# A change to a kernel

A Trainium2 kernel in raw Bass. Each change is traced through the code before it is run; then its result is given, and at the end why.

## The inputs

From the reference program:

~~~python
D_MODEL = 1024
BATCH = 1
SEQ = 128
DEPTH = 1
DEC_BATCH = 1
DEC_SEQ = 1024
PAST_LEN = 128
GRID_W = 64
NH = 4
DK = 128
DV = 256
D_A = NH * DV
CHUNK = 64
POOL_WINDOWS = (2, 4, 8, 16)
POOL_GROUP = 128
D_POOL = POOL_GROUP * len(POOL_WINDOWS)
D_FF = 2816
CONV_W = 3
EPS = 1e-6
IN_SIZES = (NH * DK, NH * DK, D_A, D_A, 2 * NH, 2 * NH, D_POOL, D_MODEL, D_MODEL)
IN_COLS = int(sum(IN_SIZES))
IN_SPLIT_POINTS = [int(s) for s in np.cumsum(IN_SIZES)[:-1]]
kernel_name = 'bidir_mlstm_pool_hybrid_diffusion_step'
_drawn_inputs = setup_inputs
def setup_inputs(seed: int = 0) -> dict:
    key = jax.random.key(seed)
    ks = jax.random.split(key, 32)
    nrm = lambda kk, shape, s: jax.random.normal(kk, shape, jnp.float32) * s
    gain = lambda kk, shape: 1.0 + 0.05 * jax.random.normal(kk, shape, jnp.float32)
    b_i = -1.0 + 0.1 * jax.random.normal(ks[10], (DEPTH, 2 * NH), jnp.float32)
    b_f = jnp.linspace(3.0, 6.0, 2 * NH, dtype=jnp.float32)[None, :] + 0.1 * jax.random.normal(ks[11], (DEPTH, 2 * NH), jnp.float32)
    return {
        'x_prompt': nrm(ks[0], (BATCH, SEQ, D_MODEL), 1.0),
        'x_sample': nrm(ks[1], (DEC_BATCH, DEC_SEQ, D_MODEL), 1.0),
        'state_C': nrm(ks[2], (DEC_BATCH, DEPTH, 2, NH, DK, DV), DK ** -0.5),
        'state_n': nrm(ks[3], (DEC_BATCH, DEPTH, 2, NH, DK), DK ** -0.5),
        'state_m': nrm(ks[4], (DEC_BATCH, DEPTH, 2, NH), 0.5),
        'c': nrm(ks[5], (DEC_BATCH, D_MODEL), 1.0),
        'c_ctx': nrm(ks[6], (D_MODEL,), 1.0),
        'w_ada': nrm(ks[7], (DEPTH, D_MODEL, 6 * D_MODEL), 0.5 * D_MODEL ** -0.5),
        'b_ada': nrm(ks[8], (DEPTH, 6 * D_MODEL), 0.02),
        'g_pre_mix': gain(ks[9], (DEPTH, D_MODEL)),
        'g_post_mix': gain(ks[12], (DEPTH, D_MODEL)),
        'g_pre_ffn': gain(ks[13], (DEPTH, D_MODEL)),
        'g_post_ffn': gain(ks[14], (DEPTH, D_MODEL)),
        'w_in': nrm(ks[15], (DEPTH, D_MODEL, IN_COLS), D_MODEL ** -0.5),
        'b_gates': jnp.concatenate([b_i, b_f], axis=-1),
        'g_head': gain(ks[16], (DEPTH, NH, DV)),
        'w_pool': nrm(ks[17], (DEPTH, len(POOL_WINDOWS), POOL_GROUP, POOL_GROUP), POOL_GROUP ** -0.5),
        'pool_scale': 1.0 + 0.1 * jax.random.normal(ks[18], (DEPTH, D_POOL), jnp.float32),
        'w_br_a': nrm(ks[19], (DEPTH, D_A, D_MODEL), D_A ** -0.5),
        'w_br_b': nrm(ks[20], (DEPTH, D_POOL, D_MODEL), D_POOL ** -0.5),
        'w_out': nrm(ks[21], (DEPTH, D_MODEL, D_MODEL), D_MODEL ** -0.5),
        'w_up': nrm(ks[22], (DEPTH, D_MODEL, 2 * D_FF), D_MODEL ** -0.5),
        'conv_w': nrm(ks[23], (DEPTH, CONV_W, 2 * D_FF), CONV_W ** -0.5),
        'conv_b': nrm(ks[24], (DEPTH, 2 * D_FF), 0.02),
        'w_down': nrm(ks[25], (DEPTH, D_FF, D_MODEL), D_FF ** -0.5),
    }
def setup_inputs(seed=0):
    import zlib
    import numpy as np
    out = dict(_drawn_inputs(seed))
    spreads = {}
    factors = {'state_C': 8.0,
     'state_n': 8.0,
     'state_m': 8.0,
     'g_post_mix': 3.6,
     'g_pre_ffn': 2.813,
     'g_post_ffn': 3.944,
     'g_head': 6.949,
     'conv_b': 7.567,
     'pool_scale': 2.842}
    for name, (base, spread) in spreads.items():
        noise = np.random.default_rng([zlib.crc32(name.encode()), seed]).standard_normal(out[name].shape)
        drawn = base * np.exp(spread * noise) if base else spread * noise
        out[name] = __import__('jax').numpy.asarray(drawn.astype(out[name].dtype))
    for name, factor in factors.items():
        out[name] = (out[name] * factor).astype(out[name].dtype)
    return out
~~~

## The kernel

This version passes the check below. Parts that the changes do not touch are left out, as marked.

~~~python
import numpy as np
import concourse.bass as bass
from concourse import mybir
F32 = mybir.dt.float32
F32R = mybir.dt.float32r
BF16 = mybir.dt.bfloat16
ALU = mybir.AluOpType
ACT = mybir.ActivationFunctionType
P = 128
DM = 1024
KD = DM // P
CTX = 128
LAT = 1024
T = CTX + LAT
NT = T // P
NB = 3
BW = T // NB
TB = BW // P
NH = 4
# ... lines 20 to 22 left out
DFF = 2816
NF = DFF // P
# ... lines 25 to 32 left out
GR = 36
# ... lines 34 to 75 left out
def build(nc, x_prompt, x_sample, state_C, state_n, state_m, c, c_ctx, w_ada, b_ada, g_pre_mix, g_post_mix,
# ... lines 77 to 79 left out
    NM = len(mains)
    SEG_P = SEG + NT * (NH - 1) + 3
    RS = 3
    LS = 5
# ... lines 84 to 87 left out
    S_OUT = S_YA + 8
    S_FF = S_OUT + 8
# ... lines 90 to 98 left out
    N_FF = len(raw_items)
# ... lines 100 to 122 left out
    U_YA = len(uses)
    Q_FF = 3 * (U_YA + 8)
    WO = 5
# ... lines 126 to 139 left out
    coefA2 = place("coefA2", [P, KD, 2])
# ... lines 141 to 147 left out
    H_hi = place("H_hi", [P, KD, T], F32R)
    H_lo = place("H_lo", [P, KD, T], F32R)
    ring_hi = place("ring_hi", [P, RS, 1024], F32R)
    ring_lo = place("ring_lo", [P, RS, 1024], F32R)
    raw = place("raw", [P, RS, 1024])
    R = base[0]
# ... lines 154 to 202 left out
    ld = place("ld", [P, LS, T], at=LD0)
# ... lines 204 to 208 left out
    X1 = place("X1", [P, NT, DM], at=SC0 + 16 * T)
    gtb1 = place("gtb1", [P, 2, DM], at=LD0)
    xld = place("xld", [P, 2, DM], at=LD0 + 8192)
    tsc2 = place("tsc2", [P, 2, BW], at=LD0 + 16 * T + 4096)
    acc = place("acc", [P, NT, DM], at=R)
# ... lines 214 to 218 left out
    x1ld = place("x1ld", [P, 2, DM], at=FF0 + 32 * T)
    gtb2 = place("gtb2", [P, 2, DM], at=FF0 + 40 * T)
    assert FF0 + 40 * T + 8192 <= nc.sbuf_usable_end
    ps = nc.alloc_psum_tensor("ps", [P, 8, 512], F32)
# ... lines 223 to 231 left out
    x1_dram = nc.dram_tensor("z_x1", (NT, P, DM), F32, kind="Internal").ap()
    S = lambda name: nc.alloc_semaphore(name)
# ... lines 234 to 237 left out
    xt_done, xt_free = S("xt_done"), S("xt_free")
    landed = [S(f"landed{i}") for i in range(RS)]
    hi_ready, lo_ready, ada_used = S("hi_ready"), S("lo_ready"), S("ada_used")
    done0, evac0 = S("done0"), S("evac0")
    done1, evac1 = S("done1"), S("evac1")
    done2, evac2 = S("done2"), S("evac2")
    act_seq, dve_seq, pool_seq = S("act_seq"), S("dve_seq"), S("pool_seq")
    vec_done, cond_done, ada0_done, coef1 = S("vec_done"), S("cond_done"), S("ada0_done"), S("coef1")
    ss_done, rt_done, x_scaled = S("ss_done"), S("rt_done"), S("x_scaled")
    t_done, tl_done = S("t_done"), S("tl_done")
    g_lf, g_ready, g_pe, g_tok = S("g_lf"), S("g_ready"), S("g_pe"), S("g_tok")
    ones_done = S("ones_done")
    attB = S("attB")
    attA, attX, attP, attN, attC = S("attA"), S("attX"), S("attP"), S("attN"), S("attC")
    c_in, c_out = S("c_in"), S("c_out")
    hss, hrt, hscaled = S("hss"), S("hrt"), S("hscaled")
    stored = [S("stored0"), S("stored1")]
    ld_in = [S(f"ld_in{i}") for i in range(LS)]
# ... lines 256 to 261 stand in the diff
    x1_ready, x1_stored = S("x1_ready"), [S("x1s0"), S("x1s1")]
    ss2, rt2, vv2 = S("ss2"), S("rt2"), S("vv2")
    acc_zero = S("acc_zero")
    conv_a, conv_g, gel, conv_v, fhi, f_ready = S("conv_a"), S("conv_g"), S("gel"), S("conv_v"), S("fhi"), S("f_ready")
    dve_ff, fin_ss, fin_rt, fin_m, fin_o = S("dve_ff"), S("fin_ss"), S("fin_rt"), S("fin_m"), S("fin_o")
    x1_in = [S("x1_in0"), S("x1_in1")]
    s_out = S("s_out")
    taps_done = S("taps_done")
    s_outn = [S("s_outA"), S("s_outB")]
# ... lines 271 to 289 left out
    def put_out(eng, t):
        eng.wait_ge(fin_o, t + 1)
        dst = y_prompt[0] if t == 0 else y_sample[0, (t - 1) * P:t * P, :]
        eng.dma_start(dst, acc[:, t, :]).then_inc(s_outn[t % 2], 16)
    def stage_order():
# ... lines 295 to 300 left out
                out.append((kind, idx))
            if kind == "u":
                out.append(("pool", idx))
        return out + [("hm", 2 * NH - 2), ("hm", 2 * NH - 1)]
    stage_no = {it: w for w, it in enumerate(stage_order())}
# ... lines 306 to 312 stand in the diff
    SPLIT_AT += [[S_OUT - 1, S_OUT, S_OUT + 1], [S_OUT + 2, S_OUT + 3], [S_OUT + 4, S_OUT + 5, S_OUT + 6]]
    def gate_rows(pe, coef, g0):
        pe.wait_ge(coef2, 1)
        for cond in range(2):
            if g0 + cond:
                pe.wait_ge(gtb_done, g0 + cond)
            for k in range(KD):
                mm = pe.matmul(ps[:, 6 + k // 4, (k % 4) * P:(k % 4 + 1) * P],
                               coef[:, k, cond:cond + 1].to_broadcast([P, P]), ident[:, :], start=True, stop=True)
            mm.then_inc(gtb_pe, 1)
    def vcol(col, i):
        return vT[:, col:col + 1] if i is None else vT[:, bass.ds(i * 4 + col, 1)]
    def evac_q(act, q0, dst, scale, exps, done, evac, ps_):
        for b in range(NB):
            act.wait_ge(done, q0 + b + 1)
            kw_ = {} if scale is None else {"scale": scale}
            act.activation(dst[:, b * BW:(b + 1) * BW], ps_[:, b, 0:BW], ACT.Copy, **kw_).then_inc(evac, 1)
            if b == 0:
                exps()
    def free_slot(eng, s):
        if s < RS:
            return
        if s - RS < S_BR:
            eng.wait_ge(done0, unit_done_q(s - RS))
        elif s - RS < S_YA:
            eng.wait_ge(done1, 3 * (s - RS - S_BR + 1))
        elif s < S_OUT:
            eng.wait_ge(done0, 3 * (U_YA + s - RS - S_YA + 1))
        elif s < S_OUT + WO:
            eng.wait_ge(done1, 3 * KD)
# ... lines 343 to 349 stand in the diff
            sp.dma_start(ident[:, :], consts[:, H_ID:H_ID + P]).then_inc(s_id, 16)
            def ada_load(g):
                for kh in range(2):
                    ks = slice(kh * KD // 2, (kh + 1) * KD // 2)
                    src = w_ada[0].rearrange("(k p) c -> p k c", p=P)[:, ks, g * 512:(g + 1) * 512]
                    sp.dma_start(adaw[:, g, ks, :], src).then_inc(ada_in[2 * g + kh], 16)
            def x_load(b):
                if b == 0:
                    sp.dma_start(X0[:, 0, :], x_prompt[0]).then_inc(s_x[0], 16)
                t0 = max(b * TB, 1)
                rows = x_sample[0, (t0 - 1) * P:((b + 1) * TB - 1) * P, :]
                sp.dma_start(X0[:, t0:(b + 1) * TB, :], rows.rearrange("(t p) d -> p t d", p=P)).then_inc(s_x[b], 16)
# ... lines 362 to 366 left out
            for v in vecA:
                n = v.shape[0] // P
                sp.dma_start(vecs[at:at + n, 0, :], v.rearrange("(r p) -> r p", p=P)).then_inc(s_vec, 16)
                at += n
            for j, o, v in ((1, 0, conv_w[0, 0]), (1, 44, conv_w[0, 1]), (2, 0, conv_w[0, 2]), (2, 44, conv_b[0])):
                sp.dma_start(vecs[o:o + 44, j, :], v.rearrange("(r p) -> r p", p=P)).then_inc(s_vec, 16)
# ... lines 373 to 377 left out
            sp.dma_start(stage[1][:, 0:8 * P], consts[:, H_SEL:H_SEL + 8 * P]).then_inc(s_cst, 16)
            sp.dma_start(mask32[:, :], consts[:, H_MASK:H_MASK + 2 * P]).then_inc(s_cst, 16)
            for n, it in enumerate(raw_items):
                if n >= RS:
                    prev = raw_items[n - RS]
                    if prev[0] == "ada":
                        sp.wait_ge(ada_used, prev[1] + 1)
                    else:
                        sp.wait_ge(lo_ready, prev[1] + 1)
# ... lines 387 to 391 left out
                sp.dma_start(dst, src).then_inc(landed[n % RS], 16)
            def ff_load(j, i, src, by_tile):
                n0 = N_FF + j
                sp.wait_ge(lo_ready, lin(S_FF + j - RS + 1, 12, i))
# ... lines 396 to 398 left out
                sp.dma_start(dst, src).then_inc(landed[n0 % RS], 16)
# ... lines 400 to 409 left out
            with sp.Fori(0, (NC - 1) // 2) as i:
                for cc in range(2):
                    for j in range(4):
                        ff_load(4 + 6 * cc + j, i, up_src(2 + 2 * cc + j // 2, i, j % 2), True)
                    for j in range(2):
# ... lines 415 to 420 stand in the diff
            sp.wait_ge(s_out, 32)
        @block.gpsimd
        def _(pool):
            rr = reset[:, :].rearrange("p (t s) -> p t s", s=P)
            fills = ((reset[:, :], 1.0), (rr[0:4, :, 0:1], 0.0), (rr[32:36, :, P - 1:P], 0.0), (gbias[:, :], 0.0),
                     (m0t[:, :], 0.0), (mprev[:, :], 0.0))
            for n, (out, value) in enumerate(fills):
# ... lines 428 to 439 left out
            pool.dma_start(nm[0].rearrange("(r c) -> r c", c=1), Gt[4][0:4, CTX - 1:CTX]).then_inc(s_out, 16)
            pool.dma_start(nm[1].rearrange("(r c) -> r c", c=1), Gt[4][32:36, 0:1]).then_inc(s_out, 16)
            for h in range(NH):
                if h:
                    pool.wait_ge(attN, 18 * h)
# ... lines 445 to 447 left out
                pool.wait_ge(attC, 18 * h + 2)
                for d in range(2):
                    pool.dma_start(new_C[0, 0, d, h], Cctx[:, d, 0:DV]).then_inc(c_out, 16)
                    pool.dma_start(new_n[0, 0, d, h].rearrange("(r c) -> r c", c=1), Cctx[:, d, DV:VW]).then_inc(c_out, 16)
                if h == NH - 1:
                    pool.wait_ge(evac0, 3 * use_of[("hm", 2 * (NH - 2) + 1)] + 3)
                    for g in range(4):
# ... lines 455 to 469 stand in the diff
                    last, e = loads[w - LS]
                    if last == "gb":
                        pool.wait_ge(evac1, NB * (e + 1))
                    elif last == "o":
                        pool.wait_ge(hmx, e + 1)
                    elif last == "hm":
# ... lines 476 to 478 left out
                pool.dma_start(ld[:, w % LS, :], Z[what][d]).then_inc(ld_in[w % LS], 16)
            pool.wait_ge(mix_sum, NB)
            for t in range(NT):
                if t >= 2:
                    pool.wait_ge(x1_stored[t % 2], 16 * (t // 2))
                    pool.wait_ge(x_scaled, NT + t - 1)
                src = x_prompt[0] if t == 0 else x_sample[0, (t - 1) * P:t * P, :]
                pool.dma_start(xld[:, t % 2, :], src).then_inc(x_in[t % 2], 16)
                if t >= 1:
                    pool.wait_ge(x1_ready, t)
                    pool.dma_start(x1_dram[t - 1], xld[:, (t - 1) % 2, :]).then_inc(x1_stored[(t - 1) % 2], 16)
            pool.wait_ge(x1_ready, NT)
# ... lines 491 to 508 stand in the diff
                if q >= 3:
                    pe.wait_ge(evac0, q - 2)
            def mm3(out, whi, wlo, xhi, xlo, first, last):
                pe.matmul(out, whi, xhi, start=first, stop=False)
                pe.matmul(out, whi, xlo, start=False, stop=False)
                return pe.matmul(out, wlo, xhi, start=False, stop=last)
            def block_product(out, s, b, kt, xhi, xlo, pieces=None):
                r = s % RS
                for k in range(kt):
                    w = slice(k * P, (k + 1) * P)
                    tok = slice(b * BW, (b + 1) * BW)
                    mm = mm3(out, ring_hi[:, r, w], ring_lo[:, r, w], xhi[:, k, tok], xlo[:, k, tok], k == 0, k == kt - 1)
# ... lines 521 to 526 left out
            def ada_tile(a, bank, col):
                n = raw_of[("ada", a)]
                pe.wait_ge(landed[n % RS], 16 * (n // RS + 1))
                for k in range(KD):
                    mm = pe.matmul(ps[:, bank, col:col + 2], raw[:, n % RS, k * P:(k + 1) * P], condT[:, :, k],
                                   start=(k == 0), stop=(k == KD - 1))
                mm.then_inc(ada_used, 1)
            def norm_turn(Xt, out, b, k):
                for j in range(TB):
                    mm = pe.transpose(out[:, j * P:(j + 1) * P], Xt[:, b * TB + j, k * P:(k + 1) * P], ident[:, :])
                return mm
            def norm_block(Xt, q0, b, ready):
                pe.wait_ge(x_scaled, ready)
# ... lines 540 to 549 left out
            for g in range(AG):
                for k in range(KD):
                    if k % (KD // 2) == 0:
                        pe.wait_ge(ada_in[2 * g + k // (KD // 2)], 16)
                    mm = pe.matmul(ps[0:2, ROW_BANK[g], :], condT[:, :, k], adaw[:, g, k, :], start=(k == 0), stop=(k == KD - 1))
                mm.then_inc(row_done, 1)
            for a in range(ADA0):
                pe.wait_ge(row_read, a // 4 + 1)
                mm = pe.transpose(ps[:, 7, 2 * a:2 * a + 2], ada_row[:, a // 4, (a % 4) * P:(a % 4 + 1) * P], ident[0:2, 0:2])
# ... lines 559 to 563 left out
            for b in range(NB):
                if b + 1 < NB:
                    pe.wait_ge(x_scaled, TB * (b + 2))
                for k in range(KD):
# ... lines 568 to 572 left out
                    mm = mm3(ps[:, b, 0:BW], ring_hi[:, 0, w], ring_lo[:, 0, w], H_hi[:, k, tok], H_lo[:, k, tok],
                             k == 0, k == KD - 1)
                mm.then_inc(done0, 1)
            def attention_scores(h, i):
# ... lines 577 to 586 left out
                for d, cx in ((0, cf), (1, cb)):
# ... lines 588 to 594 left out
                    mm = pe.transpose(ps[:, 4, 256 + o:256 + o + P], kT[v][:, tok], ident[:, :])
# ... lines 596 to 614 left out
            def turn(src, n_src, q0):
                for b in range(NB):
                    take0(q0 + b)
                    for j in range(TB):
                        mm = n_src(ps[:, b, j * P:(j + 1) * P], b * TB + j)
# ... lines 620 to 625 left out
            for m, (kind, idx) in enumerate(mains):
# ... lines 627 to 660 left out
                if m == 2:
# ... lines 662 to 664 left out
                    for t in range(NT):
                        mm = pe.transpose(ps[:, 4, t * GR:(t + 1) * GR], Gt[4][0:GR, t * P:(t + 1) * P], ident[0:GR, 0:GR])
                    mm.then_inc(g_pe, 1)
            for d in range(KD):
                s = S_BR + d
                if d == 0:
                    pe.wait_ge(p_lo, 4)
                    pe.wait_ge(attN, 2 * NT * NH)
                pe.wait_ge(lo_ready, s + 1)
                for b in range(NB):
                    if d:
                        pe.wait_ge(evac1, 3 * (d - 1) + b + 1)
                    block_product(ps[:, 3 + b, 0:BW], s, b, 4, pT_hi, pT_lo).then_inc(done1, 1)
                if d == 1:
                    hm_turn(NH - 1)
            for d in range(KD):
                s = S_YA + d
                pe.wait_ge(lo_ready, s + 1)
                for b in range(NB):
                    take0(3 * (U_YA + d) + b)
                    r = s % RS
                    for k in range(KD):
# ... lines 687 to 690 left out
                        mm = mm3(ps[:, b, 0:BW], ring_hi[:, r, w], ring_lo[:, r, w], H_hi[:, k, tok], H_lo[:, k, tok],
                                 k == 0, k == KD - 1)
                    mm.then_inc(done0, 1)
            def out_product(t):
                bank = out_bank(t)
                if t == 1:
                    take0(Q_FF + 2)
                if t >= 2:
                    pe.wait_ge(evac2, t - 1)
# ... lines 700 to 721 stand in the diff
                if t == 0:
# ... lines 723 to 730 stand in the diff
                for k in range(KD):
                    w = slice(k * P, (k + 1) * P)
                    tok = slice(b * BW, (b + 1) * BW)
                    mm = mm3(ps[:, bank + b, 0:BW], ring_hi[:, r, w], ring_lo[:, r, w], H_hi[:, k, tok],
                             H_lo[:, k, tok], k == 0, k == KD - 1)
                mm.then_inc(done, 1)
            def up_unit(r, bank, done, freed, f, i):
                for b in range(NB):
                    up_block(r, bank, done, freed, f, b, i)
            def up_feature(j, f, i):
                pe.wait_ge(lo_ready, lin(S_FF + j + 1, 12, i))
                up_unit((S_FF + j) % RS, 0, done0, conv_g, f, i)
                pe.wait_ge(lo_ready, lin(S_FF + j + 2, 12, i))
# ... lines 744 to 747 left out
            def down_chunk(j0, ch, i):
                pe.wait_ge(lo_ready, lin(S_FF + j0 + 2, 12, i))
                pe.wait_ge(f_ready, lin(6 * (ch + 1), 12, i))
                slot = ch % 2
                for t in range(NT):
                    tok = slice(t * P, (t + 1) * P)
                    for hb in range(2):
                        pe.wait_ge(evac2, lin(NT + 18 * ch + 2 * t + hb - 1, 36, i))
                        cols = slice(hb * 512, (hb + 1) * 512)
                        out = ps[:, 6 + hb, :]
                        for k in range(2):
                            r = (S_FF + j0 + k) % RS
                            pe.matmul(out, fT_hi[:, slot, k, tok], ring_hi[:, r, cols], start=(k == 0), stop=False)
# ... lines 761 to 778 stand in the diff
            pe.wait_ge(gtb_done, 4)
            with pe.Fori(0, (NC - 1) // 2) as i:
                for cc in range(2):
                    up_chunk(4 + 6 * cc, 2 + 2 * cc, i)
                    down_chunk(8 + 6 * cc, cc, i)
            down_chunk(4 + 6 * (NC - 1), NC - 1, None)
        @block.scalar
        def _(act):
# ... lines 787 to 791 left out
            def hi_split(s):
                if s >= S_FF:
                    return ff_hi(s - S_FF, None)
                n = raw_n(s)
                w = unit_width(s)
                act.wait_ge(landed[n % RS], 16 * (n // RS + 1))
                free_slot(act, s)
                act.activation(split_of(s)[0][:, 0:w], raw[:, n % RS, 0:w], ACT.Copy).then_inc(hi_ready, 1)
            def ff_hi(j, i):
                n0 = N_FF + j
                r = (S_FF + j) % RS
                act.wait_ge(landed[n0 % RS], lin(16 * (n0 // RS + 1), 16 * (12 // RS), i))
                if j < RS:
                    free_slot(act, S_FF + j)
                else:
                    p = j - RS
                    if p < 4:
                        if p % 2:
                            act.wait_ge(done1, lin(3 * KD + 3 * (p // 2 + 1), 12, i))
                        else:
                            act.wait_ge(done0, lin(Q_FF + 3 * (p // 2 + 1), 12, i))
                        if p >= 2 and i is not None:
                            act.wait_ge(done2, lin(NT, 36, i))
                    else:
                        ch, at = 1 + (p - 4) // 6, (p - 4) % 6
                        if at < 4:
                            f = 2 * ch + at // 2
                            act.wait_ge(done1 if at % 2 else done0, lin((3 * KD if at % 2 else Q_FF) + 3 * (f + 1), 12, i))
                        else:
                            act.wait_ge(done2, lin(NT + 18 * ch, 36, i))
                act.activation(ring_hi[:, r, :], raw[:, n0 % RS, :], ACT.Copy).then_inc(hi_ready, 1)
# ... lines 823 to 832 left out
                act.activation(stat[:, 2, tiles], stat[:, 1, tiles], ACT.Sqrt).then_inc(rt_done, 1)
            x_stats(0)
            for g in range(AG):
                if g == AG - 1:
                    x_stats(1)
# ... lines 838 to 845 stand in the diff
                        act.wait_ge(tl_done, w - slots + 1)
                    parts = [(0, 0, P), (1, P, BW)] if b == 0 else [(1, 0, BW)]
                    for cond, lo, hi in parts:
                        outs = [tile[:, w % slots, lo:hi]]
                        if b and k % 2:
                            outs.append(H_hi[:, k, b * BW + lo:b * BW + hi])
                        for out in outs:
                            ins = act.activation(out, src_of(b * KD + k)[:, lo:hi], ACT.Identity,
                                                 scale=coefA[:, k, cond:cond + 1], bias=modT[:, sh + k, cond:cond + 1])
                    ins.then_inc(freed, 1)
            act.wait_ge(coef1, 1)
            for b in range(NB):
                norm_evac(lambda w: ps[:, 3 + w % 4, :], lambda w: act.wait_ge(xt_done, w + 1), xt_free, coefA1, 0, 0, tsc, 4, b)
# ... lines 859 to 863 left out
            def put(item, q_end):
                w = stage_no[item]
                act.wait_ge(evac0, q_end)
                act.dma_start(Z[item[0]][item[1]], stage[w % 2][:, :]).then_inc(stored[w % 2], 16)
            def evac_copy(q0, dst, scale=None, func=ACT.Copy):
                for b in range(NB):
                    act.wait_ge(done0, q0 + b + 1)
                    out = dst(b)
                    src = ps[:, b, 0:BW]
# ... lines 873 to 875 left out
                    act.activation(out, src, func, **kw_).then_inc(evac0, 1)
            def hm_evac(h):
                for j in range(2):
                    item = ("hm", 2 * h + j)
                    st = stage_slot(item)
# ... lines 881 to 886 stand in the diff
                    if t:
                        act.wait_ge(hss, NT * h + t)
                    out = ps[:, 7, 0:DV] if h == NH - 1 else Wt[:, :, :].rearrange("p a b -> p (a b)")
                    act.activation(out, hm[h % 2][:, t, :], ACT.Square,
                                   accum_out=hstat[:, 0, t:t + 1]).then_inc(hss, 1)
                act.wait_ge(hrt, 2 * h + 1)
                act.activation(hstat[:, 1, :], hstat[:, 0, :], ACT.Sqrt).then_inc(hrt, 1)
            hi_split(1)
            for m, (kind, idx) in enumerate(mains):
# ... lines 896 to 900 left out
                if 1 <= m <= 48 - ADA0:
                    j = ADA0 + m - 1
                    act.wait_ge(ada_used, j + 1)
                    act.wait_ge(done0, q0 + 1)
                    act.activation(modT[:, j, :], ps[:, 0, 400:402], ACT.Identity, bias=vT[:, V_BADA + j:V_BADA + j + 1])
                if kind == "gates":
                    act.wait_ge(s_wg, 16 * 9)
                    for b in range(NB):
                        tok = slice(b * BW, (b + 1) * BW)
                        act.wait_ge(done0, q0 + b + 1)
                        act.activation(Gt[0][0:GR, tok], ps[0:GR, b, 0:BW], ACT.Identity, bias=gbias[0:GR, 0:1])
                        act.activation(Gt[1][0:GR, tok], ps[64:64 + GR, b, 0:BW], ACT.Identity, bias=gbias[0:GR, 1:2]).then_inc(evac0, 1)
                    act.wait_ge(evac0, q0 + 3)
# ... lines 914 to 917 left out
                first = [True]
# ... lines 919 to 949 left out
                if m and mains[m - 1][0] == "v":
                    vi = mains[m - 1][1]
                    q1 = 3 * use_of[("turn", vi)]
                    if vi == 0:
                        act.wait_ge(s_out, 32)
                    evac_copy(q1, lambda b: vaug[(vi // 2) % 2][:, b * TB:(b + 1) * TB, (vi % 2) * P:(vi % 2 + 1) * P])
                if m == 2:
                    act.wait_ge(g_pe, 1)
                    for src, dst, f, sc_ in ((3, a_tok, ACT.Copy, 1.0), (4, en_tok, ACT.Exp, -1.0)):
                        for d in range(2):
                            ins = act.activation(dst[:, :, d, :], ps[:, src, 0:NT * GR].rearrange("p (t r) -> p t r", r=GR)
                                                 [:, :, 32 * d:32 * d + NH], f, scale=sc_)
                    ins.then_inc(g_tok, 1)
# ... lines 963 to 975 stand in the diff
                act.activation(H_hi[:, d, :], ld[:, (3 * d + 2) % LS, :], ACT.Copy).then_inc(hmhi, 1)
                if d + 1 < KD:
                    sig(3 * (d + 1))
                    sig(3 * (d + 1) + 1)
                if d == 1:
                    hm_evac(NH - 1)
            for d in range(KD):
                for s in SPLIT_AT[d]:
                    hi_split(s)
                sig(3 * KD + d)
            for b in range(NB):
                tok = slice(b * BW, (b + 1) * BW)
                act.wait_ge(mix_sum, b + 1)
                for k in range(KD):
                    act.activation(H_hi[:, k, tok], mixF[:, k, tok], ACT.Copy).then_inc(mixhi, 1)
            hi_split(S_OUT + 7)
            def gate_copy(gtb, n):
                for cond in range(2):
                    act.wait_ge(gtb_pe, n + cond + 1)
# ... lines 995 to 1017 stand in the diff
                act.activation(taps[:, e, :], vT[:, cols], ACT.Copy).then_inc(taps_done, 1)
                act.wait_ge(taps_done, lin(f + 1, 4, i))
                for half in range(2):
                    for j in splits[half]:
                        ff_hi(j, i)
                    tile = cv if half else cg
                    for b in range(NB):
                        tok = slice(b * BW, (b + 1) * BW)
                        if half:
                            act.wait_ge(done1, lin(3 * KD + 3 * f + b + 1, 12, i))
                        else:
                            act.wait_ge(done0, lin(Q_FF + 3 * f + b + 1, 12, i))
                        if f:
                            act.wait_ge(f_ready, lin(3 * f + b - 2, 12, i))
                        act.activation(tile[:, tok], ps[:, b + 3 * half, 0:BW], ACT.Identity,
                                       scale=taps[:, e, half:half + 1], bias=taps[:, e, 4 + half:5 + half]).then_inc(conv_a, 1)
# ... lines 1034 to 1058 left out
        def _(dve):
# ... lines 1060 to 1066 left out
            def lo_split(s):
                if s >= S_FF:
                    return ff_lo(s - S_FF, None)
                n, w = raw_n(s), unit_width(s)
                dve.wait_ge(hi_ready, s)
                if s == S_OUT + WO - 1:
                    dve.wait_ge(ld_used, KD + 6)
                hi, lo = split_of(s)
                sub_hi(lo[:, 0:w], raw[:, n % RS, 0:w], hi[:, 0:w]).then_inc(lo_ready, 1)
            def ff_lo(j, i):
                n0, r = N_FF + j, (S_FF + j) % RS
                dve.wait_ge(hi_ready, lin(S_FF + j, 12, i))
                sub_hi(ring_lo[:, r, :], raw[:, n0 % RS, :], ring_hi[:, r, :]).then_inc(lo_ready, 1)
# ... lines 1080 to 1089 left out
            sub_hi(spread(ring_lo[:, 0, :]), wg4, spread(ring_hi[:, 0, :])).then_inc(lo_ready, 1)
            def first_coef():
# ... lines 1092 to 1094 left out
                dve.scalar_tensor_tensor(out=coefA1[:, :, :], in0=modT[:, 8:16, :], scalar=1.0, in1=rows(V_GPM, KD),
                                         op0=ALU.add, op1=ALU.mult).then_inc(coef1, 1)
            def scale_x(b):
                tiles = slice(b * TB, (b + 1) * TB)
                dve.wait_ge(ss_done, TB * (b + 1))
                dve.tensor_scalar(stat[:, 1, tiles], stat[:, 0, tiles], 1.0 / DM, EPS, ALU.mult, ALU.add).then_inc(rt_done, 1)
                dve.wait_ge(rt_done, 2 * b + 2)
                link(dve.reciprocal(stat[:, 3, tiles], stat[:, 2, tiles]))
                for t in range(b * TB, (b + 1) * TB):
                    dve.tensor_scalar(X0[:, t, :], X0[:, t, :], stat[:, 3, t:t + 1], None, ALU.mult).then_inc(x_scaled, 1)
# ... lines 1105 to 1112 stand in the diff
                    if b == 0 or k % 2 == 0:
                        link(dve.tensor_copy(H_hi[:, k, tok], tile[:, w % slots, :]))
                    sub_hi(H_lo[:, k, tok], tile[:, w % slots, :], H_hi[:, k, tok]).then_inc(tl_done, 1)
            for b in range(NB):
                norm_split(0, tsc, 4, b)
# ... lines 1118 to 1152 left out
            def attention_weights(h, i):
# ... lines 1154 to 1162 left out
                for d in range(2):
                    last = (1 - d) * (P - 1)
# ... lines 1165 to 1167 left out
            def attention_outputs(h, i, d):
# ... lines 1169 to 1171 left out
                last = (1 - d) * (P - 1)
# ... lines 1173 to 1223 left out
            for d in range(KD):
# ... lines 1225 to 1227 left out
                dve.scalar_tensor_tensor(out=ld[:, wh, :], in0=ld[:, wh, :], scalar=vT[:, V_GH + d:V_GH + d + 1],
                                         in1=ld[:, wo, :], op0=ALU.mult, op1=ALU.mult).then_inc(hmx, 1)
                lo_split(S_BR + d + 2)
                if d == 4:
                    dve.wait_ge(evac0, Q_P1)
# ... lines 1233 to 1235 left out
                for b in range(NB):
                    tok = slice(b * BW, (b + 1) * BW)
                    dve.wait_ge(done1, 3 * d + b + 1)
                    dve.tensor_tensor(mixF[:, d, tok], ps[:, 3 + b, 0:BW], ld[:, wb, tok], ALU.mult).then_inc(evac1, 1)
                dve.wait_ge(hmhi, d + 1)
                sub_hi(H_lo[:, d, :], ld[:, wh, :], H_hi[:, d, :]).then_inc(ld_used, 1)
            for d in range(KD):
# ... lines 1243 to 1245 left out
                dve.wait_ge(sgm, 2 * KD + d + 1)
                for b in range(NB):
                    tok = slice(b * BW, (b + 1) * BW)
                    q = 3 * (U_YA + d) + b + 1
                    dve.wait_ge(done0, q)
                    dve.tensor_tensor(ld[:, wa, tok], ps[:, b, 0:BW], ld[:, wa, tok], ALU.mult).then_inc(evac0, 1)
                    dve.wait_ge(evac0, q)
                    ins = dve.tensor_tensor(mixF[:, d, tok], ld[:, wa, tok], mixF[:, d, tok], ALU.add)
                    if d == KD - 1:
                        ins.then_inc(mix_sum, 1)
                        for k in range(KD):
                            dve.wait_ge(mixhi, b * KD + k + 1)
                            ins = sub_hi(H_lo[:, k, tok], mixF[:, k, tok], H_hi[:, k, tok])
                            ins.then_inc(mix_ready, 1)
                if d < KD - 1:
# ... lines 1261 to 1266 stand in the diff
                    dve.wait_ge(gtb_done, t + 1)
                dve.wait_ge(ss2, 2 * t + 1)
                dve.tensor_scalar(stat[:, 1, t:t + 1], stat[:, 0, t:t + 1], 1.0 / DM, EPS, ALU.mult, ALU.add).then_inc(vv2, 1)
                dve.wait_ge(rt2, 2 * t + 1)
                link(dve.reciprocal(stat[:, 0, t:t + 1], stat[:, 2, t:t + 1]))
                dve.scalar_tensor_tensor(out=X1[:, t, :], in0=pair, scalar=stat[:, 0, t:t + 1], in1=gtb1[:, cond, :],
                                         op0=ALU.mult, op1=ALU.mult).then_inc(evac2, 1)
# ... lines 1274 to 1290 stand in the diff
                    n[0] += 1
                    ins.then_inc(dve_ff, 1)
                def settle():
                    dve.wait_ge(dve_ff, lin(n[0], 48, i))
                for half in range(2):
                    for j in splits[half]:
                        ff_lo(j, i)
                    tile = cv if half else cg
                    for b in range(NB):
                        dve.wait_ge(conv_a, lin(6 * f + 3 * half + b + 1, 24, i))
# ... lines 1301 to 1318 left out
                        else:
# ... lines 1320 to 1327 left out
                            sub_hi(fT_lo[:, slot, e, tok], cv[:, tok], fT_hi[:, slot, e, tok]).then_inc(f_ready, 1)
                assert n[0] == 12 * (f + 1)
            def add_halves(ch, t, i):
                for hb in range(2):
                    dve.wait_ge(done2, lin(NT + 18 * ch + 2 * t + hb + 1, 36, i))
                    cols = slice(hb * 512, (hb + 1) * 512)
                    dve.tensor_tensor(acc[:, t, cols], ps[:, 6 + hb, :], acc[:, t, cols], ALU.add).then_inc(evac2, 1)
# ... lines 1335 to 1346 left out
            ff_lo(5 + 6 * (NC - 1), None)
            def finish(t):
                dve.wait_ge(fin_rt, 2 * t + 1)
                dve.tensor_scalar(stat[:, 1, t:t + 1], stat[:, 0, t:t + 1], 1.0 / DM, EPS, ALU.mult, ALU.add).then_inc(fin_ss, 1)
                dve.wait_ge(fin_rt, 2 * t + 2)
# ... lines 1352 to 1357 stand in the diff
                if t:
                    finish(t - 1)
            finish(NT - 1)
_INS = ['x_prompt', 'x_sample', 'state_C', 'state_n', 'state_m', 'c', 'c_ctx', 'w_ada', 'b_ada', 'g_pre_mix',
        'g_post_mix', 'g_pre_ffn', 'g_post_ffn', 'w_in', 'b_gates', 'g_head', 'w_pool', 'pool_scale', 'w_br_a',
# ... lines 1363 to 1380 left out
~~~

## The check

Each version is built for the chip and then run in the instruction-level simulator with its race detector on. The run must end, and the outputs must be finite and agree with the reference within bounds. A version can fail by a data race, a semaphore race, a deadlock, NaN or inf, wrong values, a read of memory that it has not written, or a refusal by the build. The simulator fills memory that was never written with NaN and refuses most reads of bytes that still belong to an earlier tile.

## Change 1, to the kernel above

~~~diff
--- before.py
+++ after.py
@@ -256,6 +256,7 @@
     pf_in, p_hi, p_lo = S("pf_in"), S("p_hi"), S("p_lo")
     ld_used = S("ld_used")
     sgm, hmx, hmhi = S("sgm"), S("hmx"), S("hmhi")
+    ring_read = S("ring_read")
     mix_sum, mixhi, mix_ready = S("mix_sum"), S("mixhi"), S("mix_ready")
     coef2, gtb_pe, gtb_done = S("coef2"), S("gtb_pe"), S("gtb_done")
     x_in = [S("x_in0"), S("x_in1")]
@@ -306,7 +307,7 @@
     def n_stage():
         return len(stage_no)
     ROW_BANK = (0, 1, 2, 6)
-    NORM_AFTER = (3, 6, 8)
+    NORM_AFTER = (2, 5, 8)
     def out_bank(t):
         return 2 if t % 2 else 4
     SPLIT_AT = [[S_YA + d + 2] for d in range(5)]
@@ -343,7 +344,7 @@
         elif s < S_FF:
             eng.wait_ge(done0, 3 * (U_YA + s - S_OUT + 1))
         else:
-            eng.wait_ge(done2, NT)
+            eng.wait_ge(ring_read, 1)
     with nc.Block() as block:
         @block.sync
         def _(sp):
@@ -415,6 +416,13 @@
                         ff_load(8 + 6 * cc + j, i, down_src(2 * cc + j, i), False)
             for j in range(2):
                 ff_load(4 + 6 * (NC - 1) + j, None, down_src(NF - 2 + j, None), False)
+            sp.wait_ge(f_ready, NB * NF)
+            for t in range(NT):
+                if t >= 2:
+                    put_out(sp, t - 2)
+                sp.dma_start(x1ld[:, t % 2, :], x1_dram[t]).then_inc(x1_in[t % 2], 16)
+            put_out(sp, NT - 2)
+            put_out(sp, NT - 1)
             for d in range(2):
                 sp.wait_ge(s_outn[d], 16 * ((NT + 1 - d) // 2))
             sp.wait_ge(c_out, 16 * 4 * NH)
@@ -455,15 +463,16 @@
                         w = stage_no[("pool", g)]
                         pool.wait_ge(stored[w % 2], 16 * (w // 2 + 1))
                         pool.dma_start(pF[:, g, :], Z["pool"][g]).then_inc(pf_in, 16)
-            pool.wait_ge(attN, 2 * NT * NH)
-            pool.wait_ge(attC, 2 * NT * NH)
-            pool.wait_ge(c_out, 16 * 4 * NH)
-            pool.wait_ge(s_out, 32)
+            pool.wait_ge(attA, NT * NH)
             loads = []
             for d in range(KD):
                 loads += [("gb", d), ("o", d), ("hm", d)]
             loads += [("ga", d) for d in range(KD)]
             for w, (what, d) in enumerate(loads):
+                if w == 2:
+                    pool.wait_ge(attN, 2 * NT * NH)
+                    pool.wait_ge(attC, 2 * NT * NH)
+                    pool.wait_ge(c_out, 16 * 4 * NH)
                 n = stage_no[(what, d)]
                 pool.wait_ge(stored[n % 2], 16 * (n // 2 + 1))
                 if w >= LS:
@@ -491,18 +500,10 @@
             pool.dma_start(x1_dram[NT - 1], xld[:, (NT - 1) % 2, :]).then_inc(x1_stored[(NT - 1) % 2], 16)
             pool.wait_ge(done2, NT)
             pool.memset(acc[:, :, :], 0.0).then_inc(acc_zero, 1)
-            pool.wait_ge(f_ready, 3 * NF)
-            def x1_load(t):
-                pool.dma_start(x1ld[:, t % 2, :], x1_dram[t]).then_inc(x1_in[t % 2], 16)
-            x1_load(0)
-            x1_load(1)
-            for t in range(NT):
+            for t in range(NT - 1):
                 pool.wait_ge(fin_m, t + 1)
                 pool.wait_ge(x1_in[t % 2], 16 * (t // 2 + 1))
                 pool.tensor_tensor(acc[:, t, :], acc[:, t, :], x1ld[:, t % 2, :], ALU.add).then_inc(fin_o, 1)
-                put_out(pool, t)
-                if t + 2 < NT:
-                    x1_load(t + 2)
         @block.tensor
         def _(pe):
             def take0(q):
@@ -700,22 +701,27 @@
                 if t % TB == 0:
                     pe.wait_ge(mix_ready, KD * (t // TB + 1))
                 tok = slice(t * P, (t + 1) * P)
-                for k in range(KD):
+                order = list(range(WO, KD)) + list(range(WO)) if t == NT - 1 else list(range(KD))
+                for n, k in enumerate(order):
                     if t == 0:
                         pe.wait_ge(lo_ready, S_OUT + k + 1)
                     whi, wlo = split_of(S_OUT + k)
                     for x, w, first, last in ((H_hi, whi, True, False), (H_hi, wlo, False, False), (H_lo, whi, False, True)):
                         for hb in range(2):
                             mm = pe.matmul(ps[:, bank + hb, :], x[:, k, tok], w[:, hb * 512:(hb + 1) * 512],
-                                           start=(k == 0 and first), stop=(k == KD - 1 and last))
+                                           start=(n == 0 and first), stop=(n == KD - 1 and last))
+                    if t == NT - 1 and k == KD - 1:
+                        mm.then_inc(ring_read, 1)
+                    if t - 1 in NORM_AFTER[:-1]:
+                        second_norm(NORM_AFTER.index(t - 1), n)
                 mm.then_inc(done2, 1)
-            def second_norm(b):
-                pe.wait_ge(x_scaled, NT + TB * (b + 1))
-                for k in range(KD):
-                    w = b * KD + k
-                    if w >= 2:
-                        pe.wait_ge(xt_free, NB * KD + w - 1)
-                    norm_turn(X1, ps[:, 6 + w % 2, :], b, k).then_inc(xt_done, 1)
+            def second_norm(b, k):
+                if k == 0:
+                    pe.wait_ge(x_scaled, NT + TB * (b + 1))
+                w = b * KD + k
+                if w >= 2:
+                    pe.wait_ge(xt_free, NB * KD + w - 1)
+                norm_turn(X1, ps[:, 6 + w % 2, :], b, k).then_inc(xt_done, 1)
             pe.wait_ge(evac1, 3 * KD)
             for t in range(NT):
                 out_product(t)
@@ -723,8 +729,6 @@
                     gate_rows(pe, coefG1, 0)
                 if t == NORM_AFTER[0]:
                     pe.wait_ge(gtb_done, 2)
-                if t in NORM_AFTER[:-1]:
-                    second_norm(NORM_AFTER.index(t))
             def up_block(r, bank, done, freed, f, b, i):
                 if f >= 1:
                     pe.wait_ge(freed, lin(3 * f + b - 2, 12, i))
@@ -761,18 +765,23 @@
                             pe.matmul(out, fT_hi[:, slot, k, tok], ring_lo[:, r, cols], start=False, stop=False)
                             mm = pe.matmul(out, fT_lo[:, slot, k, tok], ring_hi[:, r, cols], start=False, stop=(k == 1))
                         mm.then_inc(done2, 1)
-            for b in range(NB):
-                if b == NB - 1:
-                    second_norm(b)
+            def first_up(half, b, turns):
+                bank, done = ((0, done0), (3, done1))[half]
+                r = (S_FF + half) % RS
+                if b == 0:
+                    pe.wait_ge(lo_ready, S_FF + half + 1)
+                    pe.wait_ge(evac2, NT) if half else pe.wait_ge(evac0, Q_FF)
                 pe.wait_ge(tl_done, KD * (NB + b + 1))
-                if b == 0:
-                    pe.wait_ge(evac0, Q_FF)
-                    pe.wait_ge(lo_ready, S_FF + 1)
-                for half, bank, done in ((0, 0, done0), (1, 3, done1)):
-                    if half and b == 0:
-                        pe.wait_ge(lo_ready, S_FF + 2)
-                        pe.wait_ge(evac2, NT)
-                    up_block((S_FF + half) % RS, bank, done, None, 0, b, None)
+                for k in range(KD):
+                    w = slice(k * P, (k + 1) * P)
+                    tok = slice(b * BW, (b + 1) * BW)
+                    mm = mm3(ps[:, bank + b, 0:BW], ring_hi[:, r, w], ring_lo[:, r, w], H_hi[:, k, tok],
+                             H_lo[:, k, tok], k == 0, k == KD - 1)
+                    if turns and k % 2:
+                        second_norm(NB - 1, b * KD // 2 + k // 2)
+                mm.then_inc(done, 1)
+            for half, b in ((0, 0), (0, 1), (1, 0), (1, 1), (0, 2), (1, 2)):
+                first_up(half, b, half == 1 and b < NB - 1)
             up_feature(2, 1, None)
             pe.wait_ge(xt_free, 2 * NB * KD)
             gate_rows(pe, coefG2, 2)
@@ -838,8 +847,8 @@
                     x_stats(2)
                 act.wait_ge(row_done, g + 1)
                 act.activation(ada_row[:, g, :], ps[0:2, ROW_BANK[g], :], ACT.Copy).then_inc(row_read, 1)
-            def norm_evac(src_of, ready, freed, coefA, sh, n0, tile, slots, b):
-                for k in range(KD):
+            def norm_evac(src_of, ready, freed, coefA, sh, n0, tile, slots, b, ks=range(KD)):
+                for k in ks:
                     w = n0 + b * KD + k
                     ready(b * KD + k)
                     if w - n0 >= slots:
@@ -881,6 +890,9 @@
                     q0 = 3 * use_of[item]
                     evac_copy(q0, lambda b: stage[st][:, b * BW:(b + 1) * BW])
                     put(item, q0 + 3)
+            def sig(w):
+                act.wait_ge(ld_in[w % LS], 16 * (w // LS + 1))
+                act.activation(ld[:, w % LS, :], ld[:, w % LS, :], ACT.Sigmoid).then_inc(sgm, 1)
             def hm_norm(h):
                 act.wait_ge(attN, 18 * (h + 1))
                 for t in range(NT):
@@ -963,13 +975,11 @@
                 if SEG_P <= m < SEG_P + 4:
                     act.wait_ge(pf_in, 64)
                     act.activation(pT_hi[:, m - SEG_P, :], pF[:, m - SEG_P, :], ACT.Copy).then_inc(p_hi, 1)
+                if m == NM - 1:
+                    sig(0)
+                    sig(1)
                 if seg >= 0 and seg % 9 == 8:
                     hm_norm(seg // 9)
-            def sig(w):
-                act.wait_ge(ld_in[w % LS], 16 * (w // LS + 1))
-                act.activation(ld[:, w % LS, :], ld[:, w % LS, :], ACT.Sigmoid).then_inc(sgm, 1)
-            sig(0)
-            sig(1)
             for d in range(KD):
                 hi_split(S_BR + d + 2)
                 act.wait_ge(hmx, d + 1)
@@ -995,23 +1005,27 @@
                     act.activation(gtb[:, cond, :], ps[:, 6:8, :].rearrange("p a b -> p (a b)"), ACT.Copy).then_inc(gtb_done, 1)
             gate_copy(gtb1, 0)
             act.wait_ge(mix_ready, NB * KD)
+            def second_evac(b, ks):
+                norm_evac(lambda w: ps[:, 6 + w % 2, :], lambda w: act.wait_ge(xt_done, NB * KD + w + 1), xt_free,
+                          coefA2, 24, 24, tsc2, 2, b, ks)
             for t in range(NT):
+                if t == NT - 1:
+                    hi_split(S_FF)
+                    hi_split(S_FF + 1)
                 pair = ps[:, out_bank(t):out_bank(t) + 2, :].rearrange("p a b -> p (a b)")
                 act.wait_ge(done2, t + 1)
                 act.activation(X1[:, t, :], pair, ACT.Square, accum_out=stat[:, 0, t:t + 1]).then_inc(ss2, 1)
                 act.wait_ge(vv2, 2 * t + 1)
                 act.activation(stat[:, 2, t:t + 1], stat[:, 1, t:t + 1], ACT.Sqrt).then_inc(rt2, 1)
-                if t == NT - 1:
-                    hi_split(S_FF)
+                if t - 1 in NORM_AFTER:
+                    second_evac((t - 1) // TB, range(0, 3))
                 act.wait_ge(x1_ready, t + 1)
                 act.activation(X1[:, t, :], xld[:, t % 2, :], ACT.Square, accum_out=stat[:, 3, t:t + 1]).then_inc(ss2, 1)
                 act.wait_ge(vv2, 2 * t + 2)
                 act.activation(hstat[:, 1, t:t + 1], hstat[:, 0, t:t + 1], ACT.Sqrt).then_inc(rt2, 1)
-                if t == NT - 1:
-                    hi_split(S_FF + 1)
-                if t in NORM_AFTER:
-                    norm_evac(lambda w: ps[:, 6 + w % 2, :], lambda w: act.wait_ge(xt_done, NB * KD + w + 1), xt_free,
-                              coefA2, 24, 24, tsc2, 2, NORM_AFTER.index(t))
+                if t - 1 in NORM_AFTER:
+                    second_evac((t - 1) // TB, range(3, KD))
+            second_evac(NB - 1, range(KD))
             def ff_up_act(f, e, slot, splits, i):
                 first = V_W1 + f
                 cols = slice(first, first + 5 * NF + 1, NF) if i is None else bass.ds(i * 4 + first, 6, NF)
@@ -1105,8 +1119,8 @@
             for b in range(NB):
                 scale_x(b)
             first_coef()
-            def norm_split(n0, tile, slots, b):
-                for k in range(KD):
+            def norm_split(n0, tile, slots, b, ks=range(KD)):
+                for k in ks:
                     w = n0 + b * KD + k
                     dve.wait_ge(xt_free, w + 1)
                     tok = slice(b * BW, (b + 1) * BW)
@@ -1261,6 +1275,9 @@
                     ins.then_inc(ld_used, 1)
             lo_split(S_OUT + 7)
             for t in range(NT):
+                if t == NT - 1:
+                    lo_split(S_FF)
+                    lo_split(S_FF + 1)
                 cond = 0 if t == 0 else 1
                 pair = ps[:, out_bank(t):out_bank(t) + 2, :].rearrange("p a b -> p (a b)")
                 if t < 2:
@@ -1274,17 +1291,16 @@
                 dve.wait_ge(evac2, t + 1)
                 dve.wait_ge(x_in[t % 2], 16 * (t // 2 + 1))
                 dve.tensor_tensor(xld[:, t % 2, :], X1[:, t, :], xld[:, t % 2, :], ALU.add).then_inc(x1_ready, 1)
-                if t == NT - 1:
-                    lo_split(S_FF)
+                if t - 1 in NORM_AFTER:
+                    norm_split(NB * KD, tsc2, 2, (t - 1) // TB, range(0, 3))
                 dve.wait_ge(ss2, 2 * t + 2)
                 dve.tensor_scalar(hstat[:, 0, t:t + 1], stat[:, 3, t:t + 1], 1.0 / DM, EPS, ALU.mult, ALU.add).then_inc(vv2, 1)
                 dve.wait_ge(rt2, 2 * t + 2)
                 link(dve.reciprocal(stat[:, 3, t:t + 1], hstat[:, 1, t:t + 1]))
                 dve.tensor_scalar(X1[:, t, :], xld[:, t % 2, :], stat[:, 3, t:t + 1], None, ALU.mult).then_inc(x_scaled, 1)
-                if t == NT - 1:
-                    lo_split(S_FF + 1)
-                if t in NORM_AFTER:
-                    norm_split(NB * KD, tsc2, 2, NORM_AFTER.index(t))
+                if t - 1 in NORM_AFTER:
+                    norm_split(NB * KD, tsc2, 2, (t - 1) // TB, range(3, KD))
+            norm_split(NB * KD, tsc2, 2, NB - 1)
             def ff_up_dve(f, e, slot, splits, i, before_last=None):
                 n = [12 * f]
                 def step(ins):
@@ -1352,6 +1368,11 @@
                 link(dve.reciprocal(stat[:, 3, t:t + 1], stat[:, 2, t:t + 1]))
                 dve.scalar_tensor_tensor(out=acc[:, t, :], in0=acc[:, t, :], scalar=stat[:, 3, t:t + 1],
                                          in1=gtb2[:, 0 if t == 0 else 1, :], op0=ALU.mult, op1=ALU.mult).then_inc(fin_m, 1)
+                if t == NT - 1:
+                    dve.wait_ge(fin_m, NT)
+                    dve.wait_ge(fin_o, NT - 1)
+                    dve.wait_ge(x1_in[t % 2], 16 * (t // 2 + 1))
+                    dve.tensor_tensor(acc[:, t, :], acc[:, t, :], x1ld[:, t % 2, :], ALU.add).then_inc(fin_o, 1)
             dve.wait_ge(gtb_done, 4)
             for t in range(NT):
                 add_halves(NC - 1, t, None)
~~~

### Trace

**1. The diff, hunk by hunk.**
- A new semaphore `ring_read` is added.
- `NORM_AFTER` goes from (3, 6, 8) to (2, 5, 8).
- `free_slot` for s >= S_FF waits on `ring_read` 1 instead of `done2` NT.
- SP gains the x1ld loads and `put_out`.
- Pool waits on `attA` before loads 0 and 1. The `attN`, `attC` and `c_out` waits move to w == 2, and the `s_out` 32 wait goes.
- The Pool tail loses its loads and stores and stops at tile NT-2.
- `out_product` gets a k `order`, the `ring_read` increment, and calls to `second_norm(b, n)` inside its k loop (banks 6 and 7).
- The first up products become `first_up`, with block 2's turns inside.
- `norm_evac` and `norm_split` take `ks`.
- `sig` moves earlier, with `sig(0)` and `sig(1)` at m == NM-1.
- The ACT loop over t puts `second_evac` at t-1 in `NORM_AFTER`, in two parts, with block 2 after the loop.
- DVE mirrors that.
- DVE does the last residual add.

**2. `ring_read`.** Does it fire before ring reads end? At t = 8, order = 5,6,7,0,1,2,3,4. The increment is on the last matmul at k = 7, which is n = 2. Units S_OUT+5..7 have then been read for the last time. The Trainium skill's TensorE page says matmuls complete in program order, so the increment covers k = 5 and 6 too. `start` is n == 0 and `first`, once for each of the two hb banks, and `stop` is at n == 7. Units S_OUT..S_OUT+4 have their own wait (`done1, 3 * KD`) in `free_slot`, which agrees with a separate place, though `split_of` is left out. Nothing wrong is seen here.

**3. Pool loads.** `attA` 36 now precedes writes of ld slots 0 and 1, while `attN` and `attC` follow. Whether the bytes at LD0 .. LD0+2 rows still hold buffers of the last outputs depends on the `place` lines, which are left out. The removed `s_out` 32 is also waited for by ACT at `if vi == 0: act.wait_ge(s_out, 32)`, ahead of attention. The slot overlap stays unsettled.

**4. `sig(0)` and `sig(1)` at m == NM-1.** They need `ld_in` 16, hence `attA` 36 and the stored stages of ("gb",0) and ("o",0). `hm_norm(3)` comes after them on ACT. The `attA` producer is in left-out lines, and whether its last increment needs a later ACT instruction cannot be read.

**5. The second norm on PE, middle trip t = 3.** With NORM_AFTER[:-1] = (2, 5), the line `if t - 1 in NORM_AFTER[:-1]` holds at t = 3 and t = 6. At t = 3 the k loop runs, per n, the six matmuls of k = n and then `second_norm(0, n)`:
- n = 0: `wait_ge(x_scaled, NT + 3)` = 12, for scaled tiles 0, 1 and 2. DVE gives these in its iterations 0 to 2, which need only `done2` 1 to 3. This passes, and the transpose into bank 6 gives `xt_done` 25.
- n = 1: w = 1 has no free wait. The transpose into bank 7 gives `xt_done` 26.
- n = 2: w = 2 waits for `xt_free` >= NB*KD + w - 1 = 24 + 1 = 25.

The first norm leaves `xt_free` at 24, from 3 blocks of 8. Count 25 must come from the second norm's first evacuation.

**6. Who raises `xt_free` to 25?** On ACT it is `second_evac(0, range(0, 3))`, whose first trip ends in `ins.then_inc(freed, 1)`. That call is guarded by `if t - 1 in NORM_AFTER`, so it is in ACT iteration t = 3. In program order that iteration begins:
- `act.wait_ge(done2, t + 1)`, that is `done2` >= 4
- Square, with `ss2`
- a wait on `vv2`, then Sqrt
- `second_evac`

ACT issues in order, and the skill calls its queue strict FIFO, so the evacuation cannot pass the `done2` wait.

**7. Who raises `done2` to 4?** It is `mm.then_inc(done2, 1)` after the k loop of `out_product(3)`. `mm` there is the last matmul of n = 7. `second_norm` assigns no outer `mm`, so the increment sits on that matmul, ahead only of the `second_norm(0, 7)` transposes. PE reaches it only after the waits of `second_norm(0, 2)` to `second_norm(0, 6)`. The first of those needs `xt_free` 25.

**8. Is there a way out of the cycle?** Could `done2` already be above 3? The wait `done2, t + 1` for t = 0 and the base NT in `add_halves` fix its count at one per output tile, so it is 3 here. Could ACT evacuate in iteration 2? t - 1 = 1 is not in (2, 5, 8). Could another engine raise `xt_free`? `norm_split` on DVE only waits on it and raises `tl_done`. Could PE reorder? The skill allows only weight loads to be pulled ahead, and matmuls stay in order behind the semaphore wait. The loop text of both engines is wholly printed between the relevant lines. The cycle is closed: PE at n = 2 waits for ACT, and ACT waits for the end of PE's tile 3.

**9. The code before the change.** There `second_norm` ran after `out_product(t)` had issued its `done2` increment, and ACT evacuated after the same t's statistics. The increment therefore preceded the turns. The interleaving moves the turns before tile t's increment, while the evacuation stays in the iteration headed by the wait for that same increment.

**10. Remaining places.**
- H writes for block 0 follow `xt_done`, which PE raises after products 0 to 2, so `H_hi` is not raced.
- In `first_up`, turns run at half 1 for b = 0 and 1 with k odd, giving indexes 0..3 and 4..7. Their `xt_free` comes from the trailing `second_evac(NB - 1, ...)`, which needs no later PE increment than `done2` 9.
- The DVE residual add has SBUF operands and waits for `fin_m` 9, `fin_o` 8 and `x1_in[0]` 80. Tiles 0, 2, 4, 6 and 8 are five loads, so that agrees.
- SP reloads x1ld slot t % 2 only after `put_out(t - 2)` waits for `fin_o` t - 1. That covers the read of the slot.

**11. Weighing.** The cycle in steps 5 to 8 holds on every schedule, at output tile 3, whatever the timing. The only rival met earlier is the unsettled overlap of ld slots 0 and 1 with attention buffers, which is merely possible. The forecast is a hang in the output projection, with PE waiting for `xt_free` 25 and ACT waiting for `done2` 4.

Verdict before the run: it deadlocks (chance of passing: 3 in 100).

### Result

The version deadlocked.

~~~text
DeadlockException: Deadlock detected!
simulate(): machine quiescent with 50 timeline(s) still parked — deadlock:
  core 0 I-10152: parked on SemWait { wait: SyncWait { sync_type: semaphore, id: 129, ant_name: Some("done2"), wait_mode: sem_ge_imm, wait_value: Some(4), wait_reg: None }, receive_overhead_ns: 8 }
  core 0 I-12225: parked on SemWait { wait: SyncWait { sync_type: semaphore, id: 185, ant_name: Some("ss2"), wait_mode: sem_ge_imm, wait_value: Some(7), wait_reg: None }, receive_overhead_ns: 7 }
[cut]
~~~

## Trying a fix

Steps 5 to 7 found it. In the cut message, `done2` 4 is ACT's tile 3 wait and `ss2` 7 (2·3+1) DVE's. Turns must run one product later, beside the evacuation; the same guard also cures tile 6. Moving PE alone leaves the ACT and DVE orders intact.

~~~diff
--- before.py
+++ after.py
@@ -713,6 +713,6 @@
                     if t == NT - 1 and k == KD - 1:
                         mm.then_inc(ring_read, 1)
-                    if t - 1 in NORM_AFTER[:-1]:
-                        second_norm(NORM_AFTER.index(t - 1), n)
+                    if t - 2 in NORM_AFTER[:-1]:
+                        second_norm(NORM_AFTER.index(t - 2), n)
                 mm.then_inc(done2, 1)
             def second_norm(b, k):
~~~

Turns now interleave with products 4 and 7. `done2` 4 and 7 precede them, so ACT and DVE enter iterations 3 and 6 and raise `xt_free` and `tl_done` without needing `done2` 5 or 8. `out_product(4)` needs only `evac2` 3, and counts and order are unchanged. Banks 6 and 7 stay apart from the output banks. The remaining risk is a fault hidden so far: the early `ld` loads or the moved final stores, resting partly on left-out lines. A pass is likely. Chance of passing: 84 in 100.

The patched version passed the check.

The run confirms that the cycle is gone and shows no second fault; the patched version was not run on a chip. The patch cures it, giving up turns within products 3 and 6. "must run one product later" is false: evacuating and splitting before the `done2` and `ss2` waits is another place. "needs only `evac2` 3" is false: product 4's turns also wait for `x_scaled` 12 and `xt_free` 25 to 30.

## Why change 1 failed

The deciding rule is in the code: one in-order stream must not wait for an event that needs its own later increment. Before the change, `second_norm` ran after `out_product(t)` had issued its `done2` increment. The skill page on hangs names unsatisfiable semaphore waits as a cause, so a chip would hang too (not run).

The trace in hindsight. The forecast was right, by the true cause: steps 5 to 7 decided it.

Step 5, "which need only `done2` 1 to 3": false. DVE also waits on `gtb_done`, `ss2`, `rt2`, `evac2` and `x_in`; the cycle stands.

Step 10, "needs no later PE increment than `done2` 9": false. The trailing `second_evac` waits for `xt_done` 24 + 16 + 1 = 41 up to 48, raised by the turns inside `first_up`. Nor does all the `xt_free` for those turns come from it: the first two wait for 24 + 16 - 1 = 39 and 40, which block 1's evacuation gives.

Step 4, "`hm_norm(3)` comes after them on ACT", is a guess: the lines that set `SEG`, `seg` and `mains` are left out. Steps 3 and 4 left open the ld slots and the `attA` producer, so step 11, "The only rival met earlier", is false: step 4 had left a second one. The patched version keeps those lines and passes, which settles them for the simulator only.

To carry over. When work with its own semaphore handshake is interleaved into a producer's loop, check, trip by trip, that every answer the producer waits for ahead of that loop's final increment can be given without that increment.
